# A change to a kernel

A Trainium2 kernel in raw Bass. Each change is traced through the code before it is run; then its result is given, and at the end why.

## The inputs

From the reference program:

~~~python
D_MODEL = 2048
BATCH = 1
SEQ = 256
DEPTH = 2
GRID_W = 64
CTX_LEN = 256
Q_BLOCK = 128
ROPE_THETA = 10000.0
EPS = 1e-6
ALPHA = (2 * DEPTH) ** 0.25
BETA = (8 * DEPTH) ** -0.25
N_EVEN = (DEPTH + 1) // 2
N_ODD = DEPTH // 2
CONV_WIDTH = D_MODEL // 2
CONV_SIZE = 3
MLA_HEADS = D_MODEL // 256
MLA_Q_RANK = 512
MLA_KV_RANK = 512
MLA_NOPE = 128
MLA_ROPE = 64
MLA_V = 128
MIX_EVEN = CONV_WIDTH + MLA_HEADS * MLA_V
EVEN_IN = 3 * CONV_WIDTH + MLA_Q_RANK + MLA_KV_RANK + MLA_ROPE + MIX_EVEN
GQA_HEAD_DIM = 128
GQA_HEADS = D_MODEL // GQA_HEAD_DIM
GQA_KV_HEADS = GQA_HEADS // 4
GQA_GROUP = GQA_HEADS // GQA_KV_HEADS
MIX_ODD = GQA_HEADS * GQA_HEAD_DIM
ODD_IN = MIX_ODD + 2 * GQA_KV_HEADS * GQA_HEAD_DIM + MIX_ODD
DEPTH_2 = 1
W_BRANCH = D_MODEL // 2
N_BRANCH = 3
NA_HEADS = 16
NA_HEAD_DIM = W_BRANCH // NA_HEADS
NA_WIN_H = 8
NA_WIN_W = 16
POOL_WINDOWS = (2, 4, 8, 16)
POOL_GROUPS = len(POOL_WINDOWS)
POOL_GROUP_DIM = W_BRANCH // POOL_GROUPS
RWKV_LORA = 64
def setup_inputs(seed=0):
    out = dict(first_inputs(seed))
    for name, value in second_inputs(seed + 1).items():
        if name != "x":
            out[name + "_2"] = value
    return out
def setup_inputs(seed=0):
    import zlib
    import numpy as np
    out = dict(_drawn_inputs(seed))
    spreads = {}
    factors = {'ctx': 8.0,
     'c_ctx': 4.717,
     'b_mod': 8.0,
     'a_q_norm': 8.0,
     'a_w_qb': 8.0,
     'a_kv_norm': 8.0,
     'a_w_kvb': 4.69,
     'c_w_in': 3.213,
     'c_q_norm': 8.0,
     'c_k_norm': 8.0,
     'c_w_out': 3.177,
     'norm_g_2': 3.87,
     'b_mod_2': 3.977,
     'na_rpb_2': 200.0,
     'pool_scale_2': 14.931,
     'rw_w2_2': 8.0,
     'rw_k_k_2': 128.843,
     'rw_k_a_2': 4.744,
     'rw_lnx_g_2': 64.0,
     'rw_lnx_b_2': 200.0}
    for name, (base, spread) in spreads.items():
        noise = np.random.default_rng([zlib.crc32(name.encode()), seed]).standard_normal(out[name].shape)
        drawn = base * np.exp(spread * noise) if base else spread * noise
        out[name] = jnp.asarray(drawn.astype(out[name].dtype))
    for name, factor in factors.items():
        out[name] = (out[name] * factor).astype(out[name].dtype)
    return out
~~~

## The kernel

This version passes the check below. Parts that the changes do not touch are left out, as marked.

~~~python
import math
from contextlib import ExitStack
import concourse.bass as bass
from concourse import mybir
F32 = mybir.dt.float32
ALU = mybir.AluOpType
ACT = mybir.ActivationFunctionType
AX = mybir.AxisListType.X
ds = bass.ds
P = 128
D = 2048
SEQ = 256
W = D // 2
KD = D // P
# ... lines 15 to 26 left out
HG = 4
# ... lines 28 to 31 left out
    for dst, src in pairs:
# ... lines 33 to 39 left out
class FirstMods:
    def __init__(self, nc, st, name, w, x_sources, vectors):
        self.nc, self.name = nc, name
        self.src = w.rearrange("(p k) n -> p k n", p=P)
# ... lines 44 to 49 left out
        self.bias = st.enter_context(nc.sbuf_tensor(f"{name}_bias", [P, 2 * KD], F32))
# ... lines 51 to 60 left out
        for n, src in enumerate(self.x_sources):
# ... lines 62 to 66 left out
    def run(self, ident, cond_tile, turned, cols, norm_cols, load_next, wait_zeros):
# ... lines 68 to 71 left out
        with ExitStack() as st:
# ... lines 73 to 76 left out
            rows_cleared, pick_ready, vec_turned, x_turned, read, copied, cols_turned, cols_ready = [
                nc.alloc_semaphore(f"{name}_{s}") for s in names]
# ... lines 79 to 121 left out
            def _(v):
# ... lines 123 to 132 left out
                for g in range(0, n_groups, 2):
                    v.wait_ge(x_turned, g + 1)
                    to, ps = x_group(g)
                    v.tensor_copy(to, ps).then_inc(x_evicted[0], 1)
                v.wait_ge(x_evicted[1], n_groups // 2)
                for c in range(self.n_chunks):
# ... lines 139 to 141 left out
                    for who in range(2):
                        last = v.tensor_tensor(cols[:, who * 48 + 4 * c:who * 48 + 4 * c + 4], col_ps[c % 2][:, who:8:2],
# ... lines 144 to 151 left out
            def _(act):
                for g in range(1, n_groups, 2):
                    act.wait_ge(x_turned, g + 1)
                    to, ps = x_group(g)
# ... lines 156 to 381 left out
def attention(nc, name, ident, loops, heads, q_tiles, parts, q_src, k_src, v_src, dv, out,
# ... lines 383 to 385 left out
    kv = 1 if shared_k else heads
# ... lines 387 to 395 left out
    with ExitStack() as st:
# ... lines 397 to 408 left out
        ps = [st.enter_context(nc.psum_tensor(f"{name}_ps{b}", [P, NCH], F32)) for b in range(8)]
# ... lines 410 to 587 left out
    def __init__(self, nc, st, name, cond, chunks, n_buffers, n_pieces, n_acc=2):
        self.cond, self.chunks, self.NB, self.NP, self.KP, self.NA = cond, chunks, n_buffers, n_pieces, KD // n_pieces, n_acc
# ... lines 590 to 631 left out
class ModRows:
    def __init__(self, nc, st, name, ident, jobs, n_cols_jobs, banks, turned_rows, part):
        self.ident, self.jobs, self.n_cols_jobs, self.banks, self.turned_rows = ident, jobs, n_cols_jobs, banks, turned_rows
# ... lines 635 to 639 left out
        self.made, self.summed, self.copied, self.rows_loaded, self.added, self.turned, self.taken = [
            nc.alloc_semaphore(f"{name}_{s}") for s in ("made", "summed", "copied", "rows_loaded", "added", "turned", "taken")]
# ... lines 642 to 650 left out
        src = self.jobs[j][0]
# ... lines 652 to 655 left out
        for n, (rows, biases, out, factor) in enumerate(self.turned_rows):
# ... lines 657 to 683 left out
    def take(self, v):
# ... lines 685 to 689 left out
        for n, (rows, biases, out, factor) in enumerate(self.turned_rows):
            v.wait_ge(self.turned, n + 1)
            src = self.banks[2 + n][:, 0:64].rearrange("p (c x) -> p c x", c=2)
            to = out.rearrange("p (c x) -> p c x", c=2)
# ... lines 694 to 711 left out
NH, HD = 16, 64
F_A, F_B, F_K, F_BH, F_KH, F_WC, F_V, F_R, F_AV = range(9)
# ... lines 714 to 755 left out
def mix_latents(nc, name, proj, I, rw, outlet):
    mixed, feat = rw["mixed"], rw["feat"]
# ... lines 758 to 795 left out
def mix_context(nc, name, proj, I, rw, last_job):
    mixed, feat = rw["mixed"], rw["feat"]
# ... lines 798 to 831 left out
PAIR_LOADS = ((0, 0), (0, 1), (1, 0), (1, 1), (1, 2), (1, 3), (0, 2), (0, 3))
class Store:
    def __init__(self, nc, st, jobs, n_slots):
        self.jobs, self.NS = jobs, n_slots
        self.pair = [isinstance(j[0], tuple) for j in jobs]
# ... lines 837 to 843 left out
        self.slot = [st.enter_context(nc.sbuf_tensor(f"store_w{s}", [P, KD // 4, NCH], F32)) for s in range(n_slots)]
        self.w_loaded = [nc.alloc_semaphore(f"store_w_loaded{s}") for s in range(n_slots)]
        self.quarter_read, self.tile_done, self.piece_read, self.piece_made = [
            nc.alloc_semaphore(f"store_{s}") for s in ("quarter_read", "tile_done", "piece_read", "piece_made")]
# ... lines 848 to 889 left out
    def load(self, sp, end):
        for i in range(self.issued, min(end, len(self.loads))):
            n, q = self.loads[i]
            if self.pair[n]:
                side, q = PAIR_LOADS[q]
# ... lines 895 to 907 left out
    def quarter(self, i):
        return self.slot[i % self.NS]
# ... lines 910 to 927 left out
class Ring:
# ... lines 929 to 932 left out
        self.pair = [isinstance(job[0], tuple) for job in jobs]
# ... lines 934 to 936 left out
        self.bank = [st.enter_context(nc.psum_tensor(f"{name}_ps{b}", [P, NCH], F32)) for b in range(n_banks)]
# ... lines 938 to 957 left out
        product, n, j = self.claims[m - self.NB]
        if product == "tile":
            wait_tile_taken(self.first[n] + j)
        elif product in (1, 5):
# ... lines 962 to 970 left out
    def units(self, pe, n):
# ... lines 972 to 974 left out
        for q in range(4):
            i = self.store.load_of[self.base + n] + q
            self.store.wait_quarter(pe, i)
            for j, tb in enumerate(tbs):
                out = self.out(self.first[n] + j)
                for k in range(kq):
                    lhs = act_tile(q * kq + k, tb)
                    if len(tbs) == 1:
                        to, first, last = self.thirds(out)[(q * kq + k) % 3], q * kq + k < 3, q * kq + k >= KT - 3
                    else:
                        to, first, last = out, q == 0 and k == 0, q == 3 and k == kq - 1
# ... lines 986 to 1006 left out
        for product in PAIR_ORDER:
# ... lines 1008 to 1032 left out
        earlier = [x for x in range(n) if self.pair[x]]
# ... lines 1034 to 1089 left out
        before = sum(len(job[1]) * (job[0].shape[0] // P) for job in self.jobs[:n])
# ... lines 1091 to 1136 left out
        if self.made is not None and product in self.STEPS:
            pe.wait_ge(self.made, (self.STEPS.index(product) + 1) * len(self.low))
def project_pairs(nc, name, store, outlet, inputs, projections, side, n_banks=8):
# ... lines 1140 to 1200 left out
def project(nc, name, store, outlet, act_tile, projections, side, n_banks=8):
    with ExitStack() as st:
# ... lines 1203 to 1205 left out
        thirds = [[st.enter_context(nc.sbuf_tensor(f"{name}_third{n}{r}", [2, NCH], F32)) for r in range(3)]
# ... lines 1207 to 1245 left out
def out_norm_pairs(nc, name, store, outlet, ident, mixed, mixed_buffer, rows_t, turned_in, spare, w_out, x_src, x_dst, gate_rows, gate_bias,
                   gain, bias, scale, shift, projections, side, rms=False):
    with ExitStack() as st:
# ... lines 1249 to 1275 left out
        before = outlet.take(sum(n_out))
        tp = [st.enter_context(nc.psum_tensor(f"{name}_tp{b}", [P, NCH], F32)) for b in range(4)]
        (pe_done, dve_done, act_done, vec_loaded, gate_made, centred, squared, varied, rooted, turned) = [
            nc.alloc_semaphore(f"{name}_{s}") for s in (
# ... lines 1280 to 1334 left out
        def after(eng, who, *item):
            eng.wait_ge(sem_of[who], place[who, item])
# ... lines 1337 to 1399 left out
        def _(v):
# ... lines 1401 to 1415 left out
            def sum_(what, n):
# ... lines 1417 to 1428 left out
                x, tb, side = result(what, n)
# ... lines 1430 to 1434 left out
                v.scalar_tensor_tensor(zt(tb)[:, cols[c]], zt(tb)[:, cols[c]], ALPHA, y, ALU.mult, ALU.add,
                                       accum_out=stat[tb][:, c:c + 1]).then_inc(dve_done, 1)
# ... lines 1437 to 1450 left out
            def norm(tb):
# ... lines 1452 to 1464 left out
                v.scalar_tensor_tensor(zt(tb)[:, :], zt(tb)[:, :], s[:, 13:14], affine[:, 1, :], ALU.mult,
                                       ALU.add).then_inc(dve_done, 1)
            def rms_(tb):
# ... lines 1468 to 1477 left out
                v.tensor_scalar(turn_source(tb)[:, :], zt(tb)[:, :], s[:, 21:22], None, ALU.mult).then_inc(dve_done, 1)
            def mixed_(tb):
# ... lines 1480 to 1482 left out
                last.then_inc(dve_done, 1)
            def turn(tb):
# ... lines 1485 to 1489 left out
                last.then_inc(dve_done, 1)
# ... lines 1491 to 1517 left out
        def _(act):
# ... lines 1519 to 1546 left out
            def mixed_(tb):
# ... lines 1548 to 1550 left out
                last.then_inc(act_done, 1)
            def turn(tb):
# ... lines 1553 to 1559 left out
                last.then_inc(act_done, 1)
# ... lines 1561 to 1566 left out
            def copy(t):
# ... lines 1568 to 1572 left out
                act.activation(stage[i % 4][:, :w.shape[1]], g.out(t), ACT.Copy).then_inc(act_done, 1)
                after(act, "act", "copy", t)
                outlet.store(act, i, dst(tbs[j]), w.shape[1])
            def store_result(what, n):
                if n < NO:
                    return
                x, tb, side = result(what, n)
# ... lines 1580 to 1618 left out
def features_and_project(nc, name, store, outlet, ident, proj, I, C, rw, act_tile, projections, mix, pool_w, pool_scale, pooled_to):
    feat, bonus = rw["feat"], rw["bonus"]
    G, GD, HALF = 4, W // 4, W // 2
    with ExitStack() as st:
# ... lines 1623 to 1636 left out
        ps = [st.enter_context(nc.psum_tensor(f"{name}_ps{b}", [P, HALF], F32)) for b in range(4)]
# ... lines 1638 to 1640 left out
        (lora_w_loaded, vec_loaded, sums_loaded, lora_turned, lora_ready, pre_done, pre_biased, gates_ready, sums_done, exps_ready,
         feats_done, pool_loaded, scale_loaded, pooled, diffed, mapped, scaled, pool_stored, copied) = [
            nc.alloc_semaphore(f"{name}_{s}") for s in (
# ... lines 1644 to 1651 left out
        chunks = (slice(0, HD), slice(HD, P))
# ... lines 1653 to 1693 left out
        def _(pe):
            def lora_(n):
                pe.wait_ge(lora_loaded[n % 2], 16 * (n // 2 + 1))
                pe.transpose(ps[2][:, 0:P], lora[n % 2][:, :], ident).then_inc(lora_turned, 1)
# ... lines 1698 to 1734 left out
            def products():
# ... lines 1736 to 1740 left out
            run = {"lora": lora_, "pre": pre, "sums": sums_, "pool": pool_, "map": map_}
# ... lines 1742 to 1813 left out
        def _(act):
# ... lines 1815 to 1843 left out
            def pool_(a):
                act.wait_ge(pooled, a + 1)
                act.activation(diff[:, :, :], pp[:, :, :], ACT.Copy).then_inc(diffed, 1)
# ... lines 1847 to 1855 left out
            run = {"lora": lora_, "pre": pre, "sums": sums_, "pool": pool_, "copy": copy}
# ... lines 1857 to 1860 left out
        def _(pool):
# ... lines 1862 to 1889 left out
            def store(i):
# ... lines 1891 to 1893 left out
                pool.dma_start(feat[d, 0:6, rows, cs].rearrange("f t c -> t f c"), outs[d][:, 0:6, :]).then_inc(stored[d], 16)
                if n < 2:
                    pool.dma_start(feat[d, F_R, rows, cs], outs[d][:, 6, :]).then_inc(stored[d], 16)
# ... lines 1897 to 1925 left out
def latents_and_project(nc, name, store, outlet, ident, sources, scale, projections, side, sources_of):
    WL, KL = 512, 4
    with ExitStack() as st:
        def sb(n, shape):
            return st.enter_context(nc.sbuf_tensor(f"{name}_{n}", shape, F32))
        turned = sb("turned", [P, 8 * WL])
# ... lines 1932 to 1956 left out
        def _(pe):
# ... lines 1958 to 1964 left out
            def products():
# ... lines 1966 to 2027 left out
def attend_and_project(nc, name, store, outlet, ident, plan, scale, dv, act_tile, projections, lead, last_source, first=None,
                       mod_jobs=None, rows_t=None, conv_src=None, inputs=None):
    with ExitStack() as st:
# ... lines 2031 to 2045 left out
        (filled, turn_copied, scored, maxed, exped, p_copied, summed, scaled, zeroed, masked, mask_loaded, copied, gated,
         conv_loaded) = [
            nc.alloc_semaphore(f"{name}_{s}") for s in (
# ... lines 2049 to 2052 left out
        rows = ModRows(nc, st, f"{name}_rows", ident, *mod_jobs[0:2], sc + tp, mod_jobs[2],
                       [rows_t[:, 2 * s:2 * s + 2, W:D] for s in range(2)]) if mod_jobs else None
# ... lines 2055 to 2172 left out
        def _(pe):
# ... lines 2174 to 2212 left out
            def products():
# ... lines 2214 to 2342 left out
        def _(act):
# ... lines 2344 to 2348 left out
            def prob_(u):
                m = use_of["prob", u]
                act.wait_ge(filled, m + 1)
                act.activation(prob_t[u % 2][:, :units[u].n], tp[m % 2][:, :units[u].n], ACT.Copy).then_inc(p_copied, 1)
# ... lines 2353 to 2376 left out
            def result(what, n):
                w, tbs, func, dst = projections[n]
                x, tb, side = result_of[what]
# ... lines 2380 to 2407 left out
        def _(pool):
# ... lines 2409 to 2415 left out
            def mask(n):
# ... lines 2417 to 2421 left out
                for a in plan.biases(n):
                    last = pool.tensor_tensor(a, a, plan.mask, ALU.add)
# ... lines 2424 to 2551 left out
class Stream:
    def __init__(self, nc, st, name, store, outlet, act_tile, projections):
# ... lines 2554 to 2558 left out
        self.ps = [st.enter_context(nc.psum_tensor(f"{name}_ps{r}", [P, NCH], F32)) for r in range(2)]
# ... lines 2560 to 2591 left out
    def sum_halves(self, v, t):
# ... lines 2593 to 2596 left out
        v.tensor_tensor(self.stage(t), self.stage(t), self.ps[1][:, :], ALU.add).then_inc(self.summed, 1)
    def evict(self, act, t):
# ... lines 2599 to 2601 left out
        act.activation(self.stage(t), self.stage(t), func or ACT.Copy).then_inc(self.evicted, 1)
        act.wait_ge(self.evicted, t + 1)
        self.outlet.store(act, self.out_of + t, dst(tbs[j]))
def rwkv_scan(nc, name, store, outlet, ident, C, rw, act_tile, projections, yo, y_stored):
    feat, scan = rw["feat"], rw["scan"]
    GW = HG * HD
    with ExitStack() as st:
# ... lines 2609 to 2612 left out
        raw = [sb(f"raw{s}_", [P, 9, GW]) for s in range(2)]
        ft = sb("ft", [P, 8, P])
        at, akt, rbt, rkt = [sb(n, [P, HG, HD]) for n in ("at", "akt", "rbt", "rkt")]
        lt = sb("lt", [P, N_LEVELS, HG, HD])
        tm, tmt, y1 = sb("tm", [P, HG, HD]), sb("tmt", [P, HG, HD]), sb("y1", [P, HG, HD])
        tz = sb("tz", [P, HG, P])
        pm, m0, q = sb("pm", [P, HG, HD]), sb("m0", [P, HG, HD]), sb("q", [P, HG, HD])
        dg, m = sb("dg", [P, HG, HD]), sb("m", [P, HG, HD])
        first = [tmt[0], q[1]]
        ps = [st.enter_context(nc.psum_tensor(f"{name}_ps{d}", [P, 3, NCH], F32)) for d in range(2)]
        tables = nc.alloc_semaphore(f"{name}_tables")
        raw_loaded = [[nc.alloc_semaphore(f"{name}_raw_loaded{d}{s}") for s in range(2)] for d in range(2)]
        pe_done, dve_done, act_done, pool_done = [
            [nc.alloc_semaphore(f"{name}_{s}{d}") for d in range(2)] for s in ("pe_done", "dve_done", "act_done", "pool_done")]
        gemm_side = Stream(nc, st, f"{name}_g", store, outlet, act_tile, projections)
        block = st.enter_context(nc.Block(no_gpsimd_drain=True))
        groups = NH // HG
        steps = [([2, 3, 0, 1][s], [3, 2, 1, 0][s], s >= 2) for s in range(4)]
        rounds = [(g, s) for g in range(groups) for s in range(4)]
        levels = range(1, N_LEVELS + 1)
        def stages(eng, lat):
            return {
# ... lines 2635 to 2641 stand in the diff
        sem_of = {"pe": pe_done, "dve": dve_done, "act": act_done, "pool": pool_done}
        total = {e: sum(len(stages(e, s[2])) for s in steps) for e in sem_of}
        def after(eng, d, who, g, s, stage):
            n = sum(len(stages(who, x[2])) for x in steps[:s]) + stages(who, steps[s][2]).index(stage) + 1
            eng.wait_ge(sem_of[who][d], g * total[who] + n)
# ... lines 2647 to 2649 left out
        share = {"products": 10, "av": 1, "turned": 3, "tz": 3, "half": 5, "level": 5}
# ... lines 2651 to 2657 left out
        def mask(d, i):
            return masks[:, d, i, :].unsqueeze(1).broadcast_to([P, HG, HD])
        def quarter(d, b, o):
            return ps[d][:, b, o * GW:(o + 1) * GW].rearrange("p (h c) -> p h c", c=HD)
        chunks = [slice(0, HD), slice(HD, P)]
        def turned_chunk(d, c):
# ... lines 2664 to 2671 stand in the diff
            return masks[:, d, i, :].unsqueeze(1).unsqueeze(1).broadcast_to([P, 2, HG // 2, HD])
# ... lines 2673 to 2682 stand in the diff
                sp.dma_start(masks[c, :, :, :], C["masks"][:, :, c, c].rearrange("d i s t -> s d i t")).then_inc(tables, 16)
                sp.dma_start(eye2[c, :], C["ident"][c, c]).then_inc(tables, 16)
            def load(n, piece):
                g, s = rounds[n]
                tf, tr, lat = steps[s]
                fs = slice(2 * piece, min(2 * piece + 2, 8 if lat else 7))
                for d in range(2):
                    if n >= 2 and piece == 0:
# ... lines 2691 to 2698 stand in the diff
                    load(n, piece)
            gemm_side.load_after(sp, 0)
            for n in range(2, len(rounds)):
                for piece, stage in enumerate(PACE):
                    g, s = rounds[n - 1]
# ... lines 2704 to 2709 left out
        def _(pe):
# ... lines 2711 to 2713 left out
            def turned(d, g, s, lat):
                loaded(pe, d, g, s)
                if (g, s) != (0, 0):
                    g0, s0 = rounds[4 * g + s - 1]
                    after(pe, d, "dve", g0, s0, "m2")
                    after(pe, d, "act", g0, s0, "y" if steps[s0][2] else "outer")
                for j, f in enumerate((F_A, F_B, F_K, F_R)[:4 if lat else 3]):
                    for p in range(2):
                        mm = pe.transpose(turned_tiles(d, j // 2)[:, 2 * (j % 2) + p, :],
                                          raw[s % 2][d][:, f, p * P:(p + 1) * P], ident)
                mm.then_inc(pe_done[d], 1)
            def inner(d, o, x, y):
                for hp in range(0, HG, 2):
                    for h, to in ((hp, 0), (hp + 1, 1), (hp, 1), (hp + 1, 0)):
# ... lines 2728 to 2735 stand in the diff
                inner(d, AT, 1, 0)
                mm = inner(d, AK, 2, 0)
                if lat:
                    inner(d, RK, 2, 3)
                    mm = inner(d, RB, 1, 3)
                mm.then_inc(pe_done[d], 1)
            def av_(d, g, s, lat):
                after(pe, d, "dve", g, s, "ak")
                for h in range(HG):
                    for c in chunks:
                        mm = pe.matmul(quarter(d, 1, 0)[c, h, :], akt[d][c, h, :],
                                       raw[s % 2][d][c, F_V, h * HD:(h + 1) * HD], start=True, stop=True)
                mm.then_inc(pe_done[d], 1)
            def half(k):
                def f(d, g, s, lat):
# ... lines 2751 to 2756 left out
                    mm.then_inc(pe_done[d], 1)
                return f
            def level(k):
                def f(d, g, s, lat):
                    after(pe, d, "dve", g, s, f"y{k}")
                    after(pe, d, "act", g, s, f"tt{k - 1}")
                    for h in range(HG):
                        for c in range(2):
                            at_ = turned_chunk(d, c)
                            mm = pe.matmul(quarter(d, 0, 0)[chunks[c], h, :], y1[d][at_, h, :], tmt[d][at_, h, :], start=True, stop=True)
                    mm.then_inc(pe_done[d], 1)
                return f
            def tz_(d, g, s, lat):
                after(pe, d, "act", g, s, f"tt{N_LEVELS}")
                for h in range(HG):
                    for c in chunks:
                        x = raw[s % 2][d][c, F_A:F_AV + 1:F_AV - F_A, h * HD:(h + 1) * HD]
                        mm = pe.matmul(turned_tiles(d, 0)[c, h, :], tmt[d][c, h, :], x, start=True, stop=True)
                mm.then_inc(pe_done[d], 1)
            def outer(d, g, s, lat):
                after(pe, d, "act", g, s, "tz")
# ... lines 2778 to 2822 stand in the diff
                run[f"half{k}"], run[f"level{k}"] = half(k), level(k)
            unit = gemm_side.units(pe)
            for _n in range(units_by(0)):
                next(unit)
            for i, (g, s, stage, d) in enumerate(visits):
                run[stage](d, g, s, steps[s][2])
# ... lines 2829 to 2831 left out
        def _(v):
            v.wait_ge(tables, 64)
            eye = eye2[:, :].unsqueeze(1).broadcast_to([P, HG, HD])
            def ft_(d, g, s, lat):
                after(v, d, "pe", g, s, "turned")
                v.tensor_copy(ft[d][:, 0:4, :], turned_tiles(d, 0)).then_inc(dve_done[d], 1)
            def at_(d, g, s, lat):
# ... lines 2839 to 2843 left out
                v.sem_inc(dve_done[d], 1)
            def t0(d, g, s, lat):
                after(v, d, "pool", g, s, "eye")
                v.transpose(tm[d][:, :, :], first[d][:, :, :]).then_inc(dve_done[d], 1)
            def ak(d, g, s, lat):
                v.tensor_tensor(by_parity(akt[d]), product(d, AK), mask_by_parity(d, STRICT), ALU.mult).then_inc(dve_done[d], 1)
            def y_(k):
                def f(d, g, s, lat):
                    after(v, d, "pe", g, s, f"half{k}")
                    v.tensor_tensor(y1[d][:, :, :], quarter(d, 2, 0), eye, ALU.add).then_inc(dve_done[d], 1)
                return f
            def t_(k):
                def f(d, g, s, lat):
                    after(v, d, "pe", g, s, f"level{k}")
                    v.transpose(tm[d][:, :, :], quarter(d, 0, 0)).then_inc(dve_done[d], 1)
                return f
# ... lines 2860 to 2880 stand in the diff
                if s == 0:
                    v.drain()
                    for d in range(2):
                        v.memset(m[d][:, :, :], 0.0)
                    v.drain()
                names = stages("dve", steps[s][2])
                order = [("ft", 0), ("ft", 1), ("at", 0), ("at", 1), ("ak", 0), ("t0", 0), ("ak", 1), ("t0", 1)]
                order += [(stage, d) for stage in names[4:] for d in range(2)]
                for stage, d in order:
                    while t < tiles_by(visit_of[(g, s, made_by.get(stage, stage), d)]):
# ... lines 2891 to 2896 left out
        def _(act):
            def copies(name_of_product, pairs, turned_first=None):
                def f(d, g, s, lat):
                    if name_of_product:
                        after(act, d, "pe", g, s, name_of_product)
                    if turned_first:
                        after(act, d, "dve", g, s, turned_first)
                    for dst, src in pairs(d, lat, raw[s % 2][d]):
                        act.activation(dst, src, ACT.Copy)
                    act.drain()
                    act.sem_inc(act_done[d], 1)
                return f
# ... lines 2909 to 2924 stand in the diff
                    return [(tmt[d][:, :, :], src)]
                return [(tmt[d][chunks[1 - c], :, :], src[chunks[c]]) for c in range(2)]
            run["tt0"] = copies(None, lambda d, lat, x: swapped(d, first[d][:, :, :]) if d == 1 else [], "t0")
            for k in levels[:-1]:
                run[f"tt{k}"] = copies(f"level{k}", lambda d, lat, x: swapped(d, quarter(d, 0, 0)), f"t{k}")
            run[f"tt{N_LEVELS}"] = copies(f"level{N_LEVELS}", lambda d, lat, x: [(tmt[d][:, :, :], quarter(d, 0, 0))])
            t = 0
            for g, s in rounds:
                for stage in stages("act", steps[s][2]):
                    for d in range(2):
                        while t < tiles_by(max(0, visit_of[(g, s, {"ft": "turned", "rb_rk": "products", "tt0": "products"}.get(stage, stage.replace("tt", "level")), d)] - 6)):
# ... lines 2936 to 2941 left out
        def _(pool):
            pool.wait_ge(tables, 64)
            eye = eye2[:, :].unsqueeze(1).broadcast_to([P, HG, HD])
            for g, s in rounds:
                tf, tr, lat = steps[s]
                for d in range(2):
                    after(pool, d, "dve", g, s, "at")
                    pool.tensor_tensor(first[d][:, :, :], first[d][:, :, :], eye, ALU.add).then_inc(pool_done[d], 1)
                    pool.tensor_tensor(lt[d][:, 0, :, :], at[d][:, :, :], mask(d, FIRST + 1), ALU.mult).then_inc(pool_done[d], 1)
                for k in levels[1:]:
                    for d in range(2):
                        pool.tensor_tensor(lt[d][:, k - 1, :, :], at[d][:, :, :], mask(d, FIRST + k),
                                           ALU.mult).then_inc(pool_done[d], 1)
                if lat:
                    for t in (rbt, rkt):
# ... lines 2957 to 2959 left out
                for d in range(2):
                    loaded(pool, d, g, s)
                    pool.tensor_tensor(dg[d][:, :, :], raw[s % 2][d][:, F_WC, :].rearrange("p (h c) -> p h c", h=HG),
                                       eye, ALU.mult).then_inc(pool_done[d], 1)
# ... lines 2964 to 2975 stand in the diff
        def sb(n, shape):
            return st.enter_context(nc.sbuf_tensor(f"{name}_{n}", shape, F32))
        branch_t = sb("branch_t", [P, 24 * SEQ])
        merged_t, merged_sums = h_buffer[:, 0:KD * SEQ], h_buffer[:, KD * SEQ:2 * KD * SEQ]
        def branch_tile(b):
            return lambda k, tb: branch_t[:, (8 * b + k) * SEQ + tb * P:(8 * b + k) * SEQ + (tb + 1) * P]
        cols = [slice(c * NCH, (c + 1) * NCH) for c in range(4)]
# ... lines 2983 to 3018 left out
        own = [(2, 0), (2, 1)]
# ... lines 3020 to 3024 left out
        def pair_job(n, what, ahead=None, **extra):
# ... lines 3026 to 3067 left out
        sem_of = {"pe": pe_done, "dve": dve_done, "act": act_done}
        def after(eng, who, *item):
            eng.wait_ge(sem_of[who], place[who, item])
# ... lines 3071 to 3083 left out
        def _(pe):
# ... lines 3085 to 3094 left out
            def turn(item):
# ... lines 3096 to 3107 left out
                mm.then_inc(pe_done, 1)
# ... lines 3109 to 3121 left out
        def _(v):
            def mix(b, tb):
                v.wait_ge(mix_loaded[tb], 32 * (b + 1) if b < 2 else 64 + 32)
                val, gt = mixes[:, tb, 0, :], mixes[:, tb, 1, :]
                if b < 2:
                    v.tensor_tensor(val, val, gt, ALU.mult).then_inc(dve_done, 1)
# ... lines 3128 to 3146 left out
                v.tensor_scalar(s[:, 2, :], s[:, 0, :], 1.0 / HD, LNX_EPS, ALU.mult, ALU.add).then_inc(varied, 1)
# ... lines 3148 to 3158 left out
                v.tensor_tensor(val, yt, gt, ALU.mult).then_inc(dve_done, 1)
            def turn(item):
                v.wait_ge(pe_done, place["pe", item])
                src = bank_of(item)[:, :].rearrange("p (k t) -> p k t", t=P)
                v.tensor_copy(turned_to(item), src).then_inc(dve_done, 1)
            def add(t):
# ... lines 3165 to 3175 left out
                if b == 0:
                    v.tensor_tensor(m, g.out(t), lg, ALU.mult).then_inc(dve_done, 1)
# ... lines 3178 to 3180 left out
                v.tensor_tensor(m, m, gated[tb][:, :], ALU.add).then_inc(dve_done, 1)
            def gates():
# ... lines 3183 to 3185 left out
                v.sem_inc(dve_done, 1)
# ... lines 3187 to 3201 left out
            def sum_(what, n):
                add_up(what, n)
                slot, tb, side = result_of[what]
# ... lines 3205 to 3208 left out
                v.tensor_tensor(x[tb][:, cols[c]], x[tb][:, cols[c]], y, ALU.add).then_inc(dve_done, 1)
# ... lines 3210 to 3215 left out
            def final(tb):
# ... lines 3217 to 3224 left out
                v.scalar_tensor_tensor(x[tb], x[tb], s[:, 7:8], gain, ALU.mult, ALU.mult).then_inc(dve_done, 1)
# ... lines 3226 to 3248 left out
        def _(act):
            def squares(what, n):
                slot, tb, side = result_of[what]
# ... lines 3252 to 3261 left out
            for item in order:
                if item[0] == "logit":
                    what, n = item[1:]
                    slot, tb, side = result_of[what]
                    g.wait_added(act, n, what, 0)
                    act.activation(logit_own[side][:, tb, :], stage[slot][:, :], ACT.Sigmoid).then_inc(act_done, 1)
                elif item[0] == "snap":
                    snap(*item[1:])
                elif item[0] == "turn" and taker[item] == "act":
                    act.wait_ge(pe_done, place["pe", item])
# ... lines 3272 to 3274 left out
                    act.activation(turned_to(item), src, ACT.Copy).then_inc(act_done, 1)
# ... lines 3276 to 3287 left out
        def _(pool):
            pool.memset(half[:, :], 0.5).then_inc(half_made, 1)
            pool.wait_ge(half_made, 1)
            def load_mix(b):
                for tb in LAT:
                    if b:
                        after(pool, "dve", "mix", b - 1, tb)
                        pool.wait_ge(pe_done, place["pe", ("turn", "b", b - 1, tb, 1)])
# ... lines 3296 to 3305 left out
                if i >= 4:
                    after(pool, "dve", "add", g.first[1 + 4 * from_dram[i - 4][0] + from_dram[i - 4][1]] + 1)
                pool.dma_start(logit[i % 4][:, :, :], logit_src(b, c)).then_inc(logit_loaded[i % 4], 16)
            def load_readout(tb):
                if tb:
# ... lines 3311 to 3317 stand in the diff
                pool.wait_ge(varied, tb + 1)
                pool.tensor_tensor(stat[tb][:, 3, :], stat[tb][:, 2, :], half[:, :], ALU.pow).then_inc(powered, 1)
            load_mix(0)
            for i in range(4):
                load_logit(i)
# ... lines 3323 to 3334 left out
            pool.wait_ge(pe_done, place["pe", ("turn", "b", 2, 1, 1)])
# ... lines 3336 to 3342 left out
def build(nc, I, C, result, kind="Internal", upto=99):
# ... lines 3344 to 3369 left out
    with ExitStack() as st:
        ident_t = st.enter_context(nc.sbuf_tensor("ident", [P, P], F32))
        turned = st.enter_context(nc.sbuf_tensor("turned", [P, KD * 4 * P], F32))
        cond = st.enter_context(nc.sbuf_tensor("cond", [P, 2, KD, 2], F32))
        cols = [st.enter_context(nc.sbuf_tensor(f"cols{l}", [P, 96], F32)) for l in range(3)]
        norm_cols = st.enter_context(nc.sbuf_tensor("norm_cols", [P, 24], F32))
        ident = ident_t[:, :]
# ... lines 3377 to 3425 left out
        yo = [st.enter_context(nc.sbuf_tensor(f"scan_yo{d}", [P, HG, HD], F32)) for d in range(2)]
        y_stored = [nc.alloc_semaphore(f"scan_y_stored{d}") for d in range(2)]
# ... lines 3428 to 3440 left out
        with ExitStack() as s2:
            raw = s2.enter_context(nc.sbuf_tensor("cond_raw", [P, 2, 2, KD], F32))
# ... lines 3443 to 3617 left out
    before, upto = i[:, None] < i[None, :], i[:, None] <= i[None, :]
# ... lines 3619 to 3631 left out
def kernel(**inputs):
# ... lines 3633 to 3636 left out
    arrays, I, C = {}, {}, {}
    for name in _INS:
        arrays[f"in_{name}"] = np.ascontiguousarray(inputs[name])
        I[name] = nc.dram_tensor(f"in_{name}", arrays[f"in_{name}"].shape, F32, kind="ExternalInput").ap()
# ... lines 3641 to 3650 left out
    result = nc.dram_tensor("out_0", (1, SEQ, D), F32, kind="ExternalOutput").ap()
# ... lines 3652 to 3654 left out
~~~

## The check

Each version is built for the chip and then run in the instruction-level simulator with its race detector on. The run must end, and the outputs must be finite and agree with the reference within bounds. A version can fail by a data race, a semaphore race, a deadlock, NaN or inf, wrong values, a read of memory that it has not written, or a refusal by the build. The simulator fills memory that was never written with NaN and refuses most reads of bytes that still belong to an earlier tile. The race detector takes semaphore waits and drains, with what follows from them, as order. Queue order serves between TensorE's matmuls and transposes, except in the row-tile case below; on another engine it does not order a compute instruction's write after an earlier compute instruction's read, whatever the distance. It also counts as data races, when nothing orders them, two engines on one PSUM bank and 32-partition quadrant, reads included; two matmuls from different row tiles of one tiling mode into one bank and quadrant; and two Pool instructions in which different Q7 cores both read or both write the same 16 partitions, the cores being counted from each operand's start partition. A wait on an engine's compute instruction covers its earlier compute instructions. Most reads of SBUF or PSUM bytes last written under another tensor's name are refused, padding included.

## Change 1, to the kernel above

~~~diff
--- before.py
+++ after.py
@@ -2635,7 +2635,7 @@
                 "pe": ["turned", "products", "half1", "level1", "av"] + [f"{a}{k}" for k in levels[1:] for a in ("half", "level")]
                 + ["tz", "outer", "chain1"] + ["y"] * lat + ["chain2"],
                 "dve": ["ft", "at", "ak", "t0"] + [f"{a}{k}" for k in levels for a in ("y", "t")][:-1]
-                + ["pm", "m1", "m2"],
+                + ["pm", "m1"] + ["q", "yo"] * lat + ["m2"],
                 "act": ["ft"] + ["rb_rk"] * lat + ["tt0", "tt1", "av"] + [f"tt{k}" for k in levels[1:]] + ["tz", "outer"] + ["y"] * lat,
                 "pool": ["eye"] + [f"lt{k}" for k in levels] + ["rb", "rk"] * lat + ["dg"],
             }[eng]
@@ -2664,8 +2664,10 @@
             return chunks[c ^ d]
         def product(d, o):
             return ps[d][:, 0:2, o * P:(o + 1) * P].rearrange("p e (a c) -> p e a c", c=HD)
-        def crossed(d, b, o):
-            return ps[d][:, b:b + 2, o * P:(o + 1) * P].rearrange("p e (a c) -> p e a c", c=HD)
+        def by_chunk(t):
+            return t.rearrange("p (c a) k -> p c a k", c=2)
+        def pair(d, b, o):
+            return ps[d][:, b, o * P:(o + 1) * P].rearrange("p (a k) -> p a k", k=HD)
         def by_parity(t):
             return t.rearrange("p (a e) c -> p e a c", e=2)
         def mask_by_parity(d, i):
@@ -2673,10 +2675,11 @@
         def turned_tiles(d, b):
             return ps[d][:, b, :].rearrange("p (j c) -> p j c", c=P)
         STRICT, UPTO, FIRST = 0, 1, 2
-        PACE, N_PIECES = ("products", "level1", "level3", "level5"), 4
+        PACE, N_PIECES, N_LOADS = ("products", "level1", "level3", "level5"), 4, 8
+        PM, RBZ, M0 = range(3)
         AT, RK, AK, RB = range(4)
         def loaded(eng, d, g, s):
-            eng.wait_ge(raw_loaded[d][s % 2], 16 * N_PIECES * (2 * g + s // 2 + 1))
+            eng.wait_ge(raw_loaded[d][s % 2], 16 * N_LOADS * (2 * g + s // 2 + 1))
         @block.sync
         def _(sp):
             for c in chunks:
@@ -2691,8 +2694,14 @@
                         after(sp, d, "pe", *rounds[n - 2], "chain2")
                         after(sp, d, "pool", *rounds[n - 2], "dg")
                     r = (tf, tr)[d] * P
-                    sp.dma_start(raw[s % 2][d][:, fs, :],
-                                 feat[d, fs, r:r + P, g * GW:(g + 1) * GW].rearrange("f t c -> t f c")
+                    if fs.stop == F_WC + 1:
+                        decay = feat[d, F_WC, r:r + P, g * GW:(g + 1) * GW].rearrange("(c t) (a e k) -> c e t a k", c=2, e=2, k=HD)
+                        for c, e in ((0, 0), (1, 1), (0, 1), (1, 0)):
+                            sp.dma_start(raw[s % 2][d][chunks[e], F_WC, c * P:(c + 1) * P].rearrange("p (a k) -> p a k", k=HD), decay[c, e]
+                                         ).then_inc(raw_loaded[d][s % 2], 16)
+                    own = slice(fs.start, F_WC) if fs.stop == F_WC + 1 else fs
+                    sp.dma_start(raw[s % 2][d][:, own, :],
+                                 feat[d, own, r:r + P, g * GW:(g + 1) * GW].rearrange("f t c -> t f c")
                                  ).then_inc(raw_loaded[d][s % 2], 16)
             for n in range(2):
                 for piece in range(N_PIECES):
@@ -2728,8 +2737,6 @@
                         mm = pe.matmul(product(d, o)[chunks[to], h % 2, h // 2, :], head(ft[d], h, x)[:, chunks[to]],
                                        head(ft[d], h, y)[:, chunks[to]], start=True, stop=True)
                 return mm
-            by_quadrant = [(h, c, where) for hp in range(0, HG, 2)
-                           for h, c, where in ((hp, 0, 0), (hp, 1, 1), (hp + 1, 1, 0), (hp + 1, 0, 1))]
             def products(d, g, s, lat):
                 after(pe, d, "dve", g, s, "ft")
                 after(pe, d, "act", g, s, "ft")
@@ -2778,45 +2785,54 @@
                 if lat:
                     after(pe, d, "pool", g, s, "rb")
                 x = raw[s % 2][d]
-                for h in range(HG):
-                    ch = slice(h * HD, (h + 1) * HD)
-                    for a in chunks:
-                        pe.matmul(quarter(d, 0, 0)[a, h, :], tz[d][a, h, :HD], x[a, F_BH, ch], start=True, stop=True)
-                    for a, b in (chunks, chunks[::-1]):
-                        pe.matmul(quarter(d, 2, 0)[b, h, :], x[a, F_BH, ch], tz[d][a, h, HD:], start=True, stop=False)
-                    if lat:
-                        for a in chunks:
-                            pe.matmul(quarter(d, 1, 1)[a, h, :], tz[d][a, h, :HD], rbt[d][a, h, :], start=True, stop=False)
-                    for a, b in (chunks, chunks[::-1]):
-                        mm = pe.matmul(quarter(d, 2, 0)[b, h, :], x[a, F_KH, ch], x[a, F_V, ch], start=False, stop=True)
-                    if lat:
-                        for a in chunks:
-                            mm = pe.matmul(quarter(d, 1, 1)[a, h, :], x[a, F_R, ch], ident[a, a], start=False, stop=True)
+                for a in range(HG // 2):
+                    for what in ("p", "rb", "bz", "kv") if lat else ("p", "bz", "kv"):
+                        for c, e in ((0, 0), (1, 1), (0, 1), (1, 0)):
+                            h, rows, to = 2 * a + e, chunks[c], chunks[e]
+                            ch = slice(h * HD, (h + 1) * HD)
+                            if what == "p":
+                                pe.matmul(product(d, PM)[to, c, a, :], tz[d][rows, h, :HD], x[rows, F_BH, ch], start=True, stop=True)
+                            elif what == "rb":
+                                pe.matmul(product(d, RBZ)[to, c, a, :], tz[d][rows, h, :HD], rbt[d][rows, h, :], start=True, stop=True)
+                            elif what == "bz":
+                                pe.matmul(product(d, M0)[to, c, a, :], x[rows, F_BH, ch], tz[d][rows, h, HD:], start=True, stop=False)
+                            else:
+                                mm = pe.matmul(product(d, M0)[to, c, a, :], x[rows, F_KH, ch], x[rows, F_V, ch], start=False, stop=True)
                 mm.then_inc(pe_done[d], 1)
             def chain(i):
                 def f(d, g, s, lat):
                     after(pe, d, "dve", g, s, "pm" if i == 0 else "m1")
                     c = (d + i) % 2
-                    a, b = slice(64 * c, 64 * c + 64), slice(64 * (1 - c), 64 * (1 - c) + 64)
-                    for h in range(HG):
-                        mm = pe.matmul(turned_tiles(d, 0)[b, h, i * HD:(i + 1) * HD], pm[d][a, h, :], m[d][a, h, :],
-                                       start=True, stop=True)
+                    for a in range(HG // 2):
+                        for e in chunks:
+                            mm = pe.matmul(pair(d, 2, 2 + i)[e, a, :], by_chunk(pm[d])[e, c, a, :], by_chunk(m[d])[e, c, a, :],
+                                           start=True, stop=True)
                     mm.then_inc(pe_done[d], 1)
                 return f
             def y(d, g, s, lat):
                 after(pe, d, "dve", g, s, "m1")
+                after(pe, d, "dve", g, s, "q")
                 after(pe, d, "act", g, s, "outer")
                 after(pe, d, "pool", g, s, "rk")
-                x = raw[s % 2][d]
-                for hp in range(0, HG, 2):
-                    for n in range(3):
-                        for h, c, where in by_quadrant[2 * hp:2 * hp + 4]:
-                            a, ch = chunks[c], slice(h * HD, (h + 1) * HD)
-                            lhs, rhs = ((rbt[d][a, h, :], tz[d][a, h, HD:]), (rkt[d][a, h, :], x[a, F_V, ch]),
-                                        (q[d][a, h, :], m[d][a, h, :]))[n]
-                            mm = pe.matmul(crossed(d, 1, 2)[chunks[where], h % 2, h // 2, :], lhs, rhs,
-                                           start=(n == 0), stop=(n == 2))
-                mm.then_inc(pe_done[d], 1)
+                if d == 0:
+                    return
+                for a in range(HG // 2):
+                    for n in range(4):
+                        for b, e in ((0, 0), (0, 1), (1, 0), (1, 1)):
+                            x, h, rows, to = raw[s % 2][b], 2 * a + e, chunks[e], chunks[e ^ b]
+                            own, c = n < 3, e if n < 3 else 1 - e
+                            ch = slice(h * HD, (h + 1) * HD)
+                            lhs, rhs = ((rbt[b][rows, h, :], tz[b][rows, h, HD:]), (rkt[b][rows, h, :], x[rows, F_V, ch]),
+                                        (by_chunk(q[b])[rows, c, a, :], by_chunk(m[b])[rows, c, a, :]))[min(n, 2)]
+                            pe.matmul(pair(b, 0, 0 if own else 1)[to, a, :], lhs, rhs, start=(n in (0, 3)), stop=(n in (2, 3)))
+                    for n in range(2):
+                        for b, e in ((0, 0), (0, 1), (1, 0), (1, 1)):
+                            x, h, rows, to = raw[s % 2][b], 2 * a + e, chunks[1 - e], chunks[e ^ b]
+                            ch = slice(h * HD, (h + 1) * HD)
+                            lhs, rhs = ((rbt[b][rows, h, :], tz[b][rows, h, HD:]), (rkt[b][rows, h, :], x[rows, F_V, ch]))[n]
+                            mm = pe.matmul(pair(b, 1, 0)[to, a, :], lhs, rhs, start=(n == 0), stop=(n == 1))
+                            if (a, n, e) == (1, 1, 1):
+                                mm.then_inc(pe_done[b], 1)
             run = {"turned": turned, "products": products, "av": av_, "tz": tz_, "outer": outer,
                    "chain1": chain(0), "chain2": chain(1), "y": y}
             for k in levels:
@@ -2860,21 +2876,26 @@
             def pm_(d, g, s, lat):
                 after(v, d, "pe", g, s, "outer")
                 after(v, d, "pool", g, s, "dg")
-                v.tensor_tensor(pm[d][:, :, :], quarter(d, 0, 0), dg[d][:, :, :], ALU.add).then_inc(dve_done[d], 1)
+                v.tensor_tensor(by_chunk(pm[d]), product(d, PM), by_chunk(dg[d]), ALU.add).then_inc(dve_done[d], 1)
+            def q_(d, g, s, lat):
+                v.tensor_tensor(by_chunk(q[d]), product(d, RBZ), ft[d][:, 6:8, :].rearrange("p a (c k) -> p c a k", c=2),
+                                ALU.add).then_inc(dve_done[d], 1)
+            def yo_(d, g, s, lat):
+                after(v, d, "act", g, s, "y")
+                v.tensor_tensor(yo[d][:, 2:4, :], yo[d][:, 2:4, :], pair(d, 1, 0), ALU.add).then_inc(dve_done[d], 1)
             def m_(i):
                 def f(d, g, s, lat):
                     after(v, d, "pe", g, s, f"chain{i + 1}")
                     if i == 0:
                         after(v, d, "act", g, s, "outer")
                     c = (d + i) % 2
-                    b = slice(64 * (1 - c), 64 * (1 - c) + 64)
-                    v.tensor_tensor(m[d][b, :, :], turned_tiles(d, 0)[b, :, i * HD:(i + 1) * HD], m0[d][b, :, :],
+                    v.tensor_tensor(by_chunk(m[d])[:, 1 - c, :, :], pair(d, 2, 2 + i), by_chunk(m0[d])[:, c, :, :],
                                     ALU.add).then_inc(dve_done[d], 1)
                 return f
-            run = {"ft": ft_, "at": at_, "ak": ak, "t0": t0, "pm": pm_, "m1": m_(0), "m2": m_(1)}
+            run = {"ft": ft_, "at": at_, "ak": ak, "t0": t0, "pm": pm_, "m1": m_(0), "m2": m_(1), "q": q_, "yo": yo_}
             for k in levels:
                 run[f"y{k}"], run[f"t{k}"] = y_(k), t_(k)
-            made_by = {"ft": "turned", "at": "products", "ak": "products", "t0": "products", "pm": "outer", "m1": "chain1", "m2": "chain2"}
+            made_by = {"ft": "turned", "at": "products", "ak": "products", "t0": "products", "pm": "outer", "q": "chain1", "yo": "y", "m1": "chain1", "m2": "chain2"}
             made_by.update({f"{a}{k}": f"{b}{k}" for k in levels for a, b in (("y", "half"), ("t", "level"))})
             t = 0
             for g, s in rounds:
@@ -2909,16 +2930,15 @@
             def y(d, g, s, lat):
                 after(act, d, "pe", g, s, "y")
                 if g > 0 or s > 2:
-                    act.wait_ge(y_stored[d], 48 * (2 * g + s - 2))
-                act.activation(by_parity(yo[d]), crossed(d, 1, 2), ACT.Copy).then_inc(act_done[d], 1)
+                    act.wait_ge(y_stored[d], 64 * (2 * g + s - 2))
+                act.activation(yo[d][:, :, :], quarter(d, 0, 0), ACT.Copy).then_inc(act_done[d], 1)
             run = {
                 "ft": copies("turned", lambda d, lat, x: [(ft[d][:, 4:8 if lat else 6, :],
                                                         turned_tiles(d, 1)[:, 0:4 if lat else 2, :])]),
                 "av": copies("av", lambda d, lat, x: [(x[:, F_AV, :].rearrange("p (h c) -> p h c", h=HG), quarter(d, 1, 0))]),
                 "rb_rk": copies("products", lambda d, lat, x: [(by_parity(rbt[d]), product(d, RB)), (by_parity(rkt[d]), product(d, RK))], "ak"),
                 "tz": copies("tz", lambda d, lat, x: [(tz[d][:, :, :], turned_tiles(d, 0))]),
-                "outer": copies("outer", lambda d, lat, x: [(m0[d][:, :, :], quarter(d, 2, 0))]
-                                + ([(q[d][:, :, :], quarter(d, 1, 1))] if lat else [])),
+                "outer": copies("outer", lambda d, lat, x: [(by_chunk(m0[d]), product(d, M0))]),
                 "y": y}
             def swapped(d, src):
                 if d == 0:
@@ -2964,12 +2984,12 @@
                 if lat:
                     for d in range(2):
                         r = (tf, tr)[d] * P
-                        after(pool, d, "act", g, s, "y")
-                        to = scan[d, r:r + P, g * GW:(g + 1) * GW].rearrange("t (a e c) -> t e a c", e=2, c=HD)
-                        src = by_parity(yo[d])
-                        pool.dma_start(to[:, 0, :, :], src[:, 0, :, :]).then_inc(y_stored[d], 16)
-                        for c in range(2):
-                            pool.dma_start(to[chunks[c], 1, :, :], src[chunks[1 - c], 1, :, :]).then_inc(y_stored[d], 16)
+                        after(pool, d, "dve", g, s, "yo")
+                        to = scan[d, r:r + P, g * GW:(g + 1) * GW].rearrange("(c t) (a e k) -> c e t a k", c=2, e=2, k=HD)
+                        for side in range(2):
+                            e = side ^ d
+                            for other in range(2):
+                                pool.dma_start(to[e ^ other, e], yo[d][chunks[side], 2 * other:2 * other + 2, :]).then_inc(y_stored[d], 16)
 def merge_and_out(nc, name, store, outlet, y_stored, ident, h_inputs, h_buffer, mix_src, gate_src, scan_src, bonus_src, logit_src, w_merge, w_branch,
                   w_out, x_src, gate_row, gate_bias, final_gain, lnx_gain, lnx_bias, result):
     with ExitStack() as st:
@@ -3311,7 +3331,7 @@
                     after(pool, "dve", "mix", 2, 0)
                 else:
                     for d in range(2):
-                        pool.wait_ge(y_stored[d], 48 * 2 * NH // HG)
+                        pool.wait_ge(y_stored[d], 64 * 2 * NH // HG)
                 pool.dma_start(pad[:, 2, :], scan_src(1, tb)).then_inc(y2_loaded, 16)
                 pool.dma_start(pad[:, 3, :], bonus_src(tb)).then_inc(bonus_loaded, 16)
             def power(tb):
~~~

### Trace

1. Hunks in order.
- Stages: "dve" gains "q", "yo" in latent rounds, between "m1" and "m2"; `dve_done` counts follow from the list.
- `crossed` removed; `by_chunk`, `pair(d,b,o)` (bank b, 128 columns) added.
- `N_LOADS` = 8; `PM, RBZ, M0` = 0, 1, 2; `raw_loaded` wait.
- `load`: F_WC split into four permuted DMAs.
- `by_quadrant` removed.
- `outer`: outputs go to `product(d,·)`, banks 0/1; the `F_R`·`ident` matmul goes.
- `chain`: output in bank 2, columns 256/384.
- PE `y`: both directions issued at d=1; banks 0/1; waits for "q".
- DVE `pm_`, `q_`, `yo_`, `m_`, `made_by`.
- ACT `y`, `outer`; `y_stored` 48→64.
- Pool stores: four DMAs, after "yo". Merge wait 64.

2. Do load counts agree? Pieces: fs = 0:2, 2:4, 4:6, 6:7 or 6:8. F_WC = 5, so piece 2 has `fs.stop == 6`: four decay DMAs plus `own` = 4:5. Total 1+1+5+1 = 8 DMAs, 128 per round: matches `16 * N_LOADS`. Round (0,2) waits 256, (3,3) waits 1024. The four destinations, `chunks[e]` × columns c·128, are disjoint. The reload of a slot follows "chain2" and "dg" at piece 0 on SP. Stores: 2×2 DMAs = 64 per latent round; ACT waits 64·(2g+s−2): (0,3) 64, (1,2) 128; merge waits 64·8 = 512, eight latent rounds. Counts close.

3. Row tiles inside `outer`. `product(d,o)[to, c, a, :]` puts chunk c in bank c, with rows `chunks[c]`. Bank 0 takes only row tile 0–63, bank 1 only row tile 64–127. Earlier writers: `tz_` wrote bank 0 from both row tiles, and `outer` waits ACT "tz", which waited PE "tz". Bank 1's last writer `av_` precedes `tz_` on TensorE, so that wait covers it. Closed by `after(pe, d, "act", g, s, "tz")`.

4. Accumulation bits in `outer`. Per a: p (start), rb (start), bz (start, no stop), kv (accumulate). The Trainium skill, PSUM, says a first matmul clears the bits of the whole bank on the quadrants it writes. Between bz and kv for one (c,e) come only starts for other (c,e), which differ in bank or partition half. No open group loses its bits.

5. Readers of `outer`'s result. Old code: DVE `pm_` read `quarter(d, 0, 0)` (bank 0); ACT "outer" read `quarter(d, 2, 0)` and `quarter(d, 1, 1)` (banks 2 and 1). The banks were disjoint, so no wait joined them. New code:
- DVE: `v.tensor_tensor(by_chunk(pm[d]), product(d, PM), by_chunk(dg[d]), ALU.add)` reads banks 0 and 1, columns 0:128, all 128 partitions. Its waits are `after(v, d, "pe", g, s, "outer")` and `after(v, d, "pool", g, s, "dg")`.
- ACT: `copies("outer", ... [(by_chunk(m0[d]), product(d, M0))])` reads banks 0 and 1, columns 256:384, all 128 partitions. `turned_first` is None, so its one wait is `after(act, d, "pe", g, s, "outer")`.

6. Does anything order ACT "outer" after `pm_`? ACT's stages before it are "ft", "rb_rk" in latent rounds, "av", "tz" and the `tt` copies; these wait on PE and on DVE "ak" or `t{k}`, all earlier than "pm". PE "outer" itself precedes `pm_`. For d=1, ACT first does "outer" of d=0, which waits on nothing of DVE's "pm". No printed line gives this order.

7. Does anything order `pm_` after ACT "outer"? Pool's "dg" waits are `loaded`, DVE "at", and the rb/rk waits (lines 2957–2959, left out). Rb feeds PE `outer`, so it cannot follow ACT "outer" of the same round. DVE's first wait on ACT "outer" stands in `m_(0)`, after "pm" in the stage list. For d=1, `pm_` follows `pm_` of d=0 only. The stream work in lines 2891–2896 and 2936–2941 is left out; by the printed `Stream` lines it carries tile sums from DVE to ACT, tied to `visit − 6` on ACT, so it does not follow this round's "pm".

8. Finding. In round (0,0), d=0, both engines are released by the same `pe_done[0]` increment and read banks 0 and 1 on all four quadrants with no order between them. The Trainium skill, PSUM, says ScalarE and VectorE reads on one bank and quadrant collide even on disjoint columns, and the check counts this as a data race. It arises in a non-latent round, the first, and depends on no timing, since the detector goes by waits.

9. `chain`. Output `pair(d, 2, 2+i)[e, a, :]` with operands on rows e: row tile 0 writes quadrants 0–1, row tile 1 writes quadrants 2–3 of bank 2. It waits "pm" or "m1"; `m_` reads bank 2 after its chain; chain2 waits "m1", which covers m1's read. `m_(0)` reads `m0` after ACT "outer". Closed by those waits.

10. `q_` has no wait of its own. It follows "m1" on DVE, which waited chain1 (covering PE "outer") and ACT "outer" (drained, covering ACT's "ft" copy of `ft[d][:, 6:8]`). `turned` puts F_R at j=3, tiles 2+p of bank 1, hence `ft[:, 6:8]` holds R transposed: partitions (e,k), a=p, columns (c,t). That matches `product(d, RBZ)` as [e,k | c, a, t]. One PSUM input only: legal. ACT does not touch banks 0/1 again until "y", which follows PE "y" and so "q".

11. PE `y`. At d=0 it only waits, at d=1 it waits again and issues both directions; the waits for both d precede the matmuls. `pe_done[b]` increments once per direction at (1,1,1), each after all of that b's matmuls in TensorE order. Bank 0 takes rows e into `chunks[e^b]`: one row tile per half. Bank 1 takes rows 1−e into `chunks[e^b]`, likewise fixed. Against `outer`'s row tiles, the waits on "q" and "m1" give order. Bits: n=0 starts, n=1,2 accumulate, n=3 starts afterwards in other columns; a=1 starts after a=0 has ended.

12. Deadlock? DVE order: pm0, pm1, m1 0, m1 1, q0, q1, yo0, yo1, m2. PE `y` needs q1, issued before yo0; yo0 needs ACT y0, which needs PE y at d=1; chain2 needs only "m1". No cycle in the printed lines; `visits` is left out.

13. `yo`. ACT copies bank 0, columns 0:256: slots 0:2 own chunk (complete), slots 2:4 the q·m term of the other chunk; `yo_` adds bank 1's two terms after ACT "y". The store maps side to e = side^d and `other` to chunk e^other, matching `to = chunks[e ^ b]`. Next `turned` waits "m2", which follows "yo" on DVE. `m` in `by_chunk` layout is zeroed whole at s=0; `dg` gets the permuted decay [e,t | c,a,k], the layout of `product(d, PM)`. Values look consistent.

14. Weighing. Counts, accumulation groups, row tiles and layouts close. The one fault found is the unordered pair of steps 5–8: DVE `pm_` and ACT "outer" on banks 0 and 1 of `ps[d]`. It is met in the first round on every schedule, before any output is stored. The forecast is a data race by PSUM bank conflict.

Verdict before the run: it fails with a data race (chance of passing: 6 in 100).

### Result

The version failed with a data race.

~~~text
PsumBankConflict: PSUM bank conflict (core 0): DVE READ(scan_ps0) and the earlier Activation READ(scan_ps0) both use PSUM bank 0, partitions 0-31, and nothing orders them: the earlier instruction is Activation instruction #1046 and engine DVE is only synchronized with Activation instructions through #1044.
Prior Instruction I-25533 : ACT Activation wait:S[scan_pe_done0]>=15 out=[dt.float32@scan_m00_set:[[256, 128], [1, 256]]] in=[dt.float32@scan_ps0_set+256:[[1536, 128], [512, 2], [1, 128]], 0, 1, 0] func=ActivationFunctionType.Copy 
Current Instruction I-24218 : DVE TensorTensor wait:S[scan_pool_done0]>=7 out=[dt.float32@scan_pm0_set:[[256, 128], [1, 256]]] in=[dt.float32@scan_ps0_set:[[1536, 128], [512, 2], [1, 128]], dt.float32@scan_dg0_set:[[256, 128], [1, 256]]] op=AluOpType.add  update:S[scan_dve_done0]++1
~~~

## Trying a fix

Steps 5 to 8 found this. I-24218 is `pm_`, held by `scan_pool_done0` >= 7; I-25533 is the "outer" copy, held by `scan_pe_done0` >= 15, at `scan_ps0` offset 256. ACT is known only through #1044, not #1046. `pm_` needs that copy's completion.

~~~diff
--- before.py
+++ after.py
@@ -2875,4 +2875,5 @@
                 return f
             def pm_(d, g, s, lat):
+                after(v, d, "act", g, s, "outer")
                 after(v, d, "pe", g, s, "outer")
                 after(v, d, "pool", g, s, "dg")
~~~

ACT increments `act_done[d]` after a drain, so the new wait puts `pm_` behind the finished copy. That copy needs PE "outer" and earlier stages, never "pm", and `m_(0)` already takes the same wait, so no printed cycle or count changes. `q_` follows on DVE. The remaining risk is a hidden second fault: the order of `visits` is left out, and both directions' "y" increments are issued at d=1. The other printed orders and layouts favour a pass. Chance of passing: 80 in 100.

The patched version passed the check.

The pass confirms that the added wait closes the reported pair and lets the check end; the patched version was not run on a chip. It cures the fault. `pm_`, and through it "chain1", now follows the ACT copy, which gives up their overlap. "`pm_` needs that copy's completion" is too strong: either order of the two reads would do. The same wait in `m_(0)` is now redundant. The left-out `visits` brought no fault.

## Why change 1 failed

Two engines on one PSUM bank and 32-partition quadrant collide, reads on disjoint columns included; the rule is in the check and in the Trainium skill, "PSUM — Partial Sum Buffer". Before the change separate banks protected these lines: `pm_` read bank 0, ACT "outer" banks 2 and 1. A chip would be harmed when the reads overlap in time: the page reports status 1004 and mostly wrong data for colliding readers.

The trace in hindsight. Steps 5 to 8 decided it, and they hold. Step 4's "only starts" is inexact: for every (c,e) but the first, `kv` matmuls of other (c,e) also come between, and these clear no bits, so its conclusion stands. Step 7 rested partly on left-out lines (Pool's rb/rk waits, the stream work); the message settles that these give no order. Step 12 rested on the left-out `visits`, and step 13 ended on "Values look consistent"; the patched version keeps that code and passes, which settles both for the simulator. No second fault was named, and none showed.

To carry over. When a change repacks matmul outputs into other PSUM banks, list for each bank and quadrant the TensorE, VectorE and ScalarE instructions that read or write it, and for each pair on different engines find an order by waits, direct or through other engines. A shared wait on the matmul does not order the two readers, even on disjoint columns.
